# A change to a kernel

A Trainium2 kernel in Tile. Each change is traced through the code before it is run; then its result is given, and at the end why.

## The inputs

From the reference program:

~~~python
D_MODEL = 1024
BATCH = 1
SEQ = 512
DEPTH = 1
POOL_WINDOWS = (2, 4, 8, 16)
N_POOL_GROUPS = len(POOL_WINDOWS)
POOL_WIDTH = D_MODEL
POOL_GROUP = POOL_WIDTH // N_POOL_GROUPS
HEAD_DIM = 64
N_Q_HEADS = D_MODEL // HEAD_DIM
N_KV_HEADS = 2
GQA_GROUP = N_Q_HEADS // N_KV_HEADS
WINDOW = 128
BLOCK = 128
ROPE_DIM = HEAD_DIM // 4
ROPE_THETA = 500000.0
Q_WIDTH = N_Q_HEADS * HEAD_DIM
KV_WIDTH = N_KV_HEADS * HEAD_DIM
D_FF = 2816
CONV_WIDTH = 3
EPS = 1e-6
IN_WIDTH = POOL_WIDTH + Q_WIDTH + 2 * KV_WIDTH + 2 * D_MODEL
N_META = 16
GRID_W = 64
DN_HEADS = 4
DN_HEAD_DIM = 128
DN_WIDTH = DN_HEADS * DN_HEAD_DIM
DN_CHUNK = 64
CONV_W = 5
AT_Q_HEADS = 8
AT_KV_HEADS = 2
AT_HEAD_DIM = 64
AT_WIDTH = AT_Q_HEADS * AT_HEAD_DIM
AT_KV_WIDTH = AT_KV_HEADS * AT_HEAD_DIM
Q_BLOCK = 128
ROPE_THETA_2 = 10000.0
ROPE_AXIS_DIM = AT_HEAD_DIM // 2
D_FF_2 = 4 * D_MODEL
MIX_WIDTH = DN_WIDTH + AT_WIDTH
IN_COLS = 4 * DN_WIDTH + 4 * DN_HEADS + AT_WIDTH + 2 * AT_KV_WIDTH
def setup_inputs(seed=0):
    out = dict(first_inputs(seed))
    for name, value in second_inputs(seed + 1).items():
        if name != "x":
            out[name + "_2"] = value
    return out
def setup_inputs(seed=0):
    import zlib
    import numpy as np
    out = dict(_drawn_inputs(seed))
    spreads = {}
    factors = {'q_norm': 8.0,
     'k_norm': 8.0,
     'sinks': 53.69,
     'conv_b': 3.098,
     'dn_out_norm_2': 11.736,
     'q_norm_2': 24.29,
     'k_norm_2': 24.654,
     'norm_mix_pre_2': 2.869,
     'norm_mix_post_2': 4.116,
     'norm_mlp_pre_2': 15.132,
     'norm_mlp_post_2': 57.929}
    for name, (base, spread) in spreads.items():
        noise = np.random.default_rng([zlib.crc32(name.encode()), seed]).standard_normal(out[name].shape)
        drawn = base * np.exp(spread * noise) if base else spread * noise
        out[name] = __import__('jax').numpy.asarray(drawn.astype(out[name].dtype))
    for name, factor in factors.items():
        out[name] = (out[name] * factor).astype(out[name].dtype)
    return out
~~~

## The kernel

This version passes the check below. Parts that the changes do not touch are left out, as marked.

~~~python
from contextlib import ExitStack
import numpy as np
import concourse.bass as bass
import concourse.tile as tile
from concourse import mybir
F32 = mybir.dt.float32
F32R = mybir.dt.float32r
BF16 = mybir.dt.bfloat16
I32 = mybir.dt.int32
AF = mybir.ActivationFunctionType
ALU = mybir.AluOpType
AX = mybir.AxisListType
PSUM = bass.MemoryType.PSUM
P = 128
D = 1024
NT = 512
NM = 16
KD = D // P
EPS = 1e-6
NEG = -1e30
MAGIC = 0x5F3759DF
WU = 1024
def build(tc, I, O, dbg=None):
    nc = tc.nc
    V, S, G, T = nc.vector, nc.scalar, nc.gpsimd, nc.tensor
    es = ExitStack()
    cst = es.enter_context(tc.tile_pool(name="cst", bufs=1))
    wp = es.enter_context(tc.tile_pool(name="wp", bufs=3))
    act = es.enter_context(tc.tile_pool(name="act", bufs=1))
    dram = es.enter_context(tc.tile_pool(name="dram", bufs=1, space=bass.MemoryType.DRAM))
    sm = es.enter_context(tc.tile_pool(name="sm", bufs=2))
    SLOT = {"X": (8, NT), "Ah": (8, NM + NT), "Al": (8, NM + NT), "acc": (1, NM + NT), "sq": (2, NT), "bc": (1, NM + NT)}
    def at(name, tag, dt=F32, w=NT):
        n, full = SLOT[tag]
# ... lines 35 to 50 stand in the diff
        raw = wp.tile([P, WU], F32, name=f"wr_{name}", tag="wr", bufs=2)
        hi = pool.tile([P, WU], F32R, name=f"wh_{name}", tag="wh", bufs=bufs)
        low = pool.tile([P, WU], F32R, name=f"wl_{name}", tag="wl", bufs=bufs)
        nc.sync.dma_start(raw[:, :n], src)
        S.copy(hi[:, :n], raw[:, :n])
        G.tensor_tensor(low[:, :n], raw[:, :n], hi[:, :n].bitcast(F32), ALU.subtract)
        return hi, low
    def mm3(ps, wh, wl, xh, xl, first, last):
        T.matmul(ps, wl, xh, start=first, stop=False)
        T.matmul(ps, wh, xl, start=False, stop=False)
        T.matmul(ps, wh, xh, start=False, stop=last)
    def split(src, hi, lo, eng=None):
        S.copy(hi, src)
        (eng or V).tensor_tensor(lo, src, hi.bitcast(F32), ALU.subtract)
    def rsqrt(t, n, name, parts=P, fam="", pool=sm):
        hi = pool.tile([P, n], I32, name=f"rqi_{name}", tag=f"rqi{fam}{n}", bufs=2)[:parts]
        y = pool.tile([P, n], F32, name=f"rqy_{name}", tag=f"rqy{fam}{n}", bufs=2)[:parts]
        h = pool.tile([P, n], F32, name=f"rqh_{name}", tag=f"rqh{fam}{n}", bufs=2)[:parts]
        V.tensor_scalar(hi, t.bitcast(I32), 1, None, ALU.logical_shift_right)
        V.tensor_scalar(y.bitcast(I32), hi, -1, MAGIC, ALU.mult, ALU.add)
        for _ in range(3):
# ... lines 72 to 75 left out
    def dump(name, tiles):
        if dbg is not None and name in O:
            for j, t in enumerate(tiles):
                nc.sync.dma_start(O[name][j * t.shape[0]:(j + 1) * t.shape[0]], t)
    def skewed(n, *stages):
        for st in range(n + len(stages) - 1):
            for s, f in enumerate(stages):
                if 0 <= st - s < n:
                    f(st - s)
    at1_es = ExitStack()
    at1 = at1_es.enter_context(tc.tile_pool(name="at1", bufs=1))
# ... lines 87 to 90 left out
    nc.scalar.dma_start(vec, I["vec"])
    nc.scalar.dma_start(pos, I["pos"])
    nc.scalar.dma_start(c1, I["c1"])
    nc.scalar.dma_start(ident, I["ident"])
# ... lines 95 to 106 left out
    def norm_rows(acc, dim, name, meta=False, bc=None, tiles=range(4)):
# ... lines 108 to 110 left out
        ps = bank(f"nr_{name}", "pv")
        for j, c in enumerate(tiles):
            T.matmul(ps[:, j:j + 1], acc[:, o + c * P:o + (c + 1) * P], ones[:, 0:1], start=True, stop=True)
        t = sm.tile([P, n], F32, name=f"nt_{name}", tag=f"nrt{n}")
        if meta:
            V.memset(t[:, nt:n], 1.0)
            T.matmul(ps[:NM, nt:n], acc[:, 0:NM], ones[:, 0:1], start=True, stop=True)
# ... lines 118 to 120 left out
        if bc is None:
            bc = at(f"bc_{name}", "bc", w=o + NT)
        dg = at(f"dg_{name}", "sq", w=nt * P).rearrange("p (c t) -> p c t", c=nt)
        V.tensor_tensor(dg, bcast(ident[:, None, :], [P, nt, P]), bcast(r[:, :nt, None], [P, nt, P]), ALU.mult)
        pb = bank(f"nb_{name}", "pv")
        T.matmul(pb[:, :nt * P], ones, dg.rearrange("p c t -> p (c t)"), start=True, stop=True)
        S.copy(bc[:, o + tiles[0] * P:o + tiles[0] * P + nt * P], pb[:, :nt * P])
        if meta:
            dm = sm.tile([NM, NM], F32, name=f"dm_{name}", tag="dm", bufs=1)
            V.tensor_scalar(dm, ident[:NM, :NM], r[:NM, nt:n], None, ALU.mult)
            pm = bank(f"nm_{name}", "pv")
            T.matmul(pm[:, :NM], ones[:NM, :], dm, start=True, stop=True)
            S.copy(bc[:, :NM], pm[:, :NM])
        return r, bc
    def add_sq(acc, src, name, first, eng=None):
        if first:
            S.activation(acc, src, AF.Square)
            return
        sq = at(f"sq_{name}", "sq", w=src.shape[1])
        S.activation(sq, src, AF.Square)
        (eng or V).tensor_tensor(acc, acc, sq, ALU.add)
    def scaled_split(src, g, hh, hl):
        S.activation(hh, src, AF.Copy, scale=g)
        V.scalar_tensor_tensor(hl, src, g, hh.bitcast(F32), ALU.mult, ALU.subtract)
    def norm_cols(xs, gname, name):
        hs, ls = [], []
        acc = at(f"acc{name}", "acc")
        for k in range(KD):
            hh, hl = at(f"{name}h{k}", "Ah", F32R), at(f"{name}l{k}", "Al", F32R)
            scaled_split(xs[k], vcol(gname, k), hh, hl)
            hs.append(hh)
            ls.append(hl)
            add_sq(acc, xs[k], f"{name}{k}", k == 0)
        return hs, ls, acc
    def proj_cols(w, name, xh, xl, ks=range(KD), tag="mm"):
        wh, wl = wload(w, WU, name)
        ps = bank(f"pc_{name}", tag)
        for j, k in enumerate(ks):
            c = slice(k * P, k * P + P)
            mm3(ps, wh[:, c], wl[:, c], xh[k], xl[k], j == 0, j == KD - 1)
        return ps
    def down(w, n0, nk, unit, name, sh, sl, cols=slice(0, NT), tag="mm"):
        ps = bank(f"dn_{name}", tag)[:, :cols.stop - cols.start]
        for j in range(0, nk, unit):
            m = min(unit, nk - j)
            wh, wl = wload(w[:, (n0 + j) * P:(n0 + j + m) * P], m * P, f"{name}_{j}")
            for jj in range(j, j + m):
                c = slice((jj - j) * P, (jj - j) * P + P)
                mm3(ps, wh[:, c], wl[:, c], sh[jj][:, cols], sl[jj][:, cols], jj == 0, jj == nk - 1)
# ... lines 170 to 173 left out
    acc1 = at("acc1", "acc")
    for k in range(KD):
        xt = at(f"x{k}", "X")
        nc.sync.dma_start(xt, I["xT"][:, k])
        hh, hl = at(f"h1h{k}", "Ah", F32R), at(f"h1l{k}", "Al", F32R)
        scaled_split(xt, vcol("attn_norm", k), hh, hl)
        h1h.append(hh)
        h1l.append(hl)
# ... lines 182 to 205 left out
    def proj_q(cb):
        pss = [bank(f"pq{cb}_{i}", ("mm", "mm", "mm", "pv")[i]) for i in range(4)]
        for kq in range(4):
            wh, wl = wload(I["w_qkv"][cb * 4 + kq], WU, f"qkv{cb}_{kq}")
            for kk in range(2):
                k = kq * 2 + kk
                c = slice(kk * NT, kk * NT + NT)
                for i in range(4):
                    t = slice(i * P, i * P + P)
                    mm3(pss[i], h1h[k][:, t], h1l[k][:, t], wh[:, c], wl[:, c], k == 0, k == KD - 1)
        for i in range(4):
            S.activation(zq[cb][i], pss[i], AF.Copy, scale=r1[:, i:i + 1])
    def proj_kv():
        pss = [bank(f"pkv{i}", "sstu"[i]) for i in range(4)]
        for kq in range(2):
            wh, wl = wload(I["w_qkv"][8 + kq], WU, f"qkv2_{kq}")
            for kk in range(4):
                k = kq * 4 + kk
                c = slice(kk * 256, kk * 256 + 256)
                for i in range(4):
                    t = slice(i * P, i * P + P)
                    mm3(pss[i][:, :256], h1h[k][:, t], h1l[k][:, t], wh[:, c], wl[:, c], k == 0, k == KD - 1)
        for i in range(4):
            S.activation(zkv[:, i], pss[i][:, :256], AF.Copy, scale=r1[:, i:i + 1])
# ... lines 230 to 236 left out
    def norm_rope(i0, ni, z, nh, w, scale, name):
# ... lines 238 to 242 left out
        ss = sm.tile([P, 8], F32, name=f"ss{name}", tag="ss")
# ... lines 244 to 286 left out
    tc.cur_priority = prio0 + 100000
# ... lines 288 to 290 left out
    prio1 = tc.cur_priority
    tc.cur_priority = prio0
    qst, prob = {}, {}
    items = [(i, kv) for kv in range(2) for i in range(4)]
    def a1_q(n):
# ... lines 296 to 298 left out
        for g in range(2):
# ... lines 300 to 305 left out
            qst[n].append(t)
    def a1_s(n):
# ... lines 308 to 313 left out
        st = sm.tile([P, 5, 8], F32, name=f"st{i}_{kv}", tag="st")
        mx, ng, es_, dn, rc = (st[:, j] for j in range(5))
        hs = slice(kv * 8, kv * 8 + 8)
        for hp in range(4):
            ps = bank(f"s{i}_{kv}_{hp}", "s")
            for j in range(2):
                h = hp * 2 + j
# ... lines 321 to 324 left out
            for j in range(2):
                h = hp * 2 + j
# ... lines 327 to 339 left out
    def a1_v(n):
# ... lines 341 to 343 left out
        pv = bank(f"pv{i}_{kv}", "pv")
        kts = [0, 1] if i else [1]
        m, last = 0, len(kts) * 2 * 3 - 1
        for kt in kts:
            tok = i - 1 + kt
            c = (kt - k0) * P
            for par in range(2):
                ps = bank(f"pt{i}_{kv}_{kt}_{par}", "tu")
# ... lines 352 to 355 left out
                split(ps, ph, pl)
                a = kv * 128 + 64 - 64 * par
                vh, vl = vph[:, tok, a:a + 128], vpl[:, tok, a:a + 128]
                for l, r in ((vl, ph), (vh, pl), (vh, ph)):
                    T.matmul(pv, l, r, start=m == 0, stop=m == last)
                    m += 1
        g = gat[kv][:, :, i * P:i * P + P]
        V.scalar_tensor_tensor(g, g, 1.0, pv.rearrange("p (t q) -> p t q", t=4), ALU.add, ALU.mult)
    skewed(8, a1_q, a1_s, a1_v)
    prio2 = tc.cur_priority
    tc.cur_priority = prio1
    ap_ = []
    wph = None
    for g in range(4):
        pdh, pdl = [], []
        for t in (2 * g, 2 * g + 1):
            ps = proj_cols(I["w_u"][t], f"u{t}", h1h, h1l)
            u = at1.tile([P, 16 + NT], F32, name=f"pu{t}", tag="pu", bufs=3)
            G.memset(u[:, :16], 0.0)
# ... lines 375 to 377 left out
            while w < (2 << g):
                s2 = at1.tile([P, 16 + NT], F32, name=f"ps{t}_{w}", tag="pu", bufs=3)
                G.tensor_tensor(s2[:, w:], s[:, w:], s[:, :16 + NT - w], ALU.add)
                if 2 * w < (2 << g):
                    G.memset(s2[:, :w], 0.0)
                s = s2
                w *= 2
            pd = at(f"pd{t}", "sq")
# ... lines 386 to 390 left out
            hl = at1.tile([P, NT], F32R, name=f"pdl{t}", tag="pdl", bufs=2)
            split(pd, hh, hl)
            pdh.append(hh)
            pdl.append(hl)
        if g % 2 == 0:
            wph, wpl = wload(I["w_pool"][g // 2], WU, f"wp{g}")
        ths = []
        for t in (2 * g, 2 * g + 1):
            ths.append(at1.tile([P, NT], F32, name=f"th{t}", tag="th", bufs=2))
            gate(t, ths[-1])
        for d in range(2):
# ... lines 402 to 406 left out
            a = at(f"ap{t}", "X")
            S.activation(a, ps, AF.Copy, scale=hps[:, t:t + 1])
            V.scalar_tensor_tensor(a, ths[d], 1.0, a, ALU.add, ALU.mult)
            ap_.append(a)
    tc.cur_priority = max(tc.cur_priority, prio2)
    mh, ml = [], []
    for t in range(8):
        V.tensor_tensor(ap_[t], ap_[t], gat[t // 4][:, t % 4], ALU.add)
        hh, hl = at(f"mh{t}", "Ah", F32R), at(f"ml{t}", "Al", F32R)
        split(ap_[t], hh, hl)
        mh.append(hh)
        ml.append(hl)
    at1_es.close()
    x1 = []
    for t in range(8):
        ps = proj_cols(I["w_out"][t], f"wo{t}", mh, ml)
        xt = at(f"xr{t}", "X")
        nc.sync.dma_start(xt, I["xT"][:, t])
        V.tensor_tensor(xt, ps, xt, ALU.add)
        x1.append(xt)
    dump("x1", x1)
    f1_es = ExitStack()
    f1 = f1_es.enter_context(tc.tile_pool(name="f1", bufs=1))
# ... lines 430 to 433 left out
    def up_conv(t):
        nup[0] += 1
        ps = proj_cols(I["w_up"][t], f"up{t}", h2h, h2l, tag=("mm", "s", "mm", "t", "mm", "s", "u")[nup[0] % 7])
# ... lines 437 to 444 left out
    for hf in range(2):
        sh, sl = [], []
        for j in range(11):
# ... lines 448 to 454 left out
            hh = f1.tile([P, NT], F32R, name=f"fh{t}", tag="fh", bufs=11)
            hl = f1.tile([P, NT], F32R, name=f"fl{t}", tag="fl", bufs=11)
            split(th, hh, hl, G)
            sh.append(hh)
            sl.append(hl)
        for t in range(8):
            ps = down(I["w_down"][t], hf * 11, 11, 6, f"wd{hf}_{t}", sh, sl)
            V.tensor_tensor(x1[t], ps, x1[t], ALU.add)
    f1_es.close()
    x2 = x1
    dump("x2", x2)
    if dbg == "b1":
        bank_es[0].close()
        es.close()
        return
    x2d = dram.tile([8, P, NT], F32, name="x2d")
# ... lines 471 to 477 stand in the diff
    a2 = a_es.enter_context(tc.tile_pool(name="a2", bufs=1))
    c2 = dp.tile([P, 656], F32, name="c2")
    nc.scalar.dma_start(c2, I["c2"])
    mask = [c2[:, d * P:d * P + P] for d in range(2)]
    tab = c2[:, 256:512].rearrange("p (i a) -> p i a", i=4)
    wqk2 = c2[:, 512:640].rearrange("p (h d) -> p h d", d=64)
    a_log, dt_b = c2[:, 640:648], c2[:, 648:656]
    zero = dp.tile([P, 1], F32, name="zero")
    G.memset(zero, 0.0)
    mt = a2.tile([P, 8, NM], F32, name="mt")
    nc.scalar.dma_start(mt, I["metaT"])
    accm = at("acc_m", "acc", w=NM + NT)
    msq = at("msq", "sq", w=P).rearrange("p (t k) -> p t k", k=8)
    S.activation(msq.rearrange("p t k -> p k t"), mt, AF.Square)
    V.tensor_reduce(accm[:, 0:NM], msq, AX.X, ALU.add)
    uh, ul = [], []
    for k in range(KD):
        g = vcol("norm_mix_pre", k)
        hh, hl = at(f"uh{k}", "Ah", F32R, NM + NT), at(f"ul{k}", "Al", F32R, NM + NT)
        scaled_split(mt[:, k], g, hh[:, :NM], hl[:, :NM])
        scaled_split(x2[k], g, hh[:, NM:], hl[:, NM:])
        uh.append(hh)
        ul.append(hl)
# ... lines 501 to 504 left out
    def proj_rows2(kvp):
        ncol = 256 if kvp else 512
        kper = WU // ncol
        tl = toks if kvp else toks[:4]
        pss = [bank(f"pa{kvp}_{i}", "sssu"[i] if kvp else ("mm", "mm", "mm", "u")[i]) for i in range(4)]
        if kvp:
            pss.append(bank("pa_m", "pv"))
        for kq in range(KD // kper):
            wh, wl = wload(I["w_aqkv"][4 * kvp + kq], WU, f"aqkv{kvp}_{kq}")
            for kk in range(kper):
                k = kq * kper + kk
                c = slice(kk * ncol, kk * ncol + ncol)
                for i, (t0, n) in enumerate(tl):
                    t = slice(t0, t0 + n)
                    mm3(pss[i][:n, :ncol], uh[k][:, t], ul[k][:, t], wh[:, c], wl[:, c], k == 0, k == KD - 1)
        for i, (t0, n) in enumerate(tl):
            S.activation(akv[:n, i] if kvp else aq[i][:n, :ncol], pss[i][:n, :ncol], AF.Copy, scale=ru[:n, i:i + 1])
    kh2 = [dp.tile([P, NM + NT], F32R, name=f"kh2{kv}", tag="k2", bufs=4) for kv in range(2)]
    kl2 = [dp.tile([P, NM + NT], F32R, name=f"kl2{kv}", tag="k2", bufs=4) for kv in range(2)]
    v2 = dp.tile([P, 5, 320], F32, name="v2")
    for a in (0, 128, 256):
        G.memset(v2[:, :, a:a + 64], 0.0)
    def norm_rope2(E, pool, i0, ni, z, n, nh, w, scale, name):
# ... lines 528 to 532 left out
        ss = sm.tile([P, 8], F32, name=f"ss2{name}", tag="ss")[:n, :m]
        V.tensor_reduce(ss, q0, AX.X, ALU.add)
        V.tensor_scalar(ss, ss, 1.0 / 64, EPS, ALU.mult, ALU.add)
        r = rsqrt(ss, m, f"2{name}", parts=n)
# ... lines 537 to 540 left out
        if i0 is None:
# ... lines 542 to 558 left out
    def kv_prep2():
# ... lines 560 to 564 left out
        for kv in range(2):
# ... lines 566 to 568 left out
            split(ps, kh2[kv][:, :NT], kl2[kv][:, :NT])
# ... lines 570 to 572 left out
        for kv in range(2):
            split(ps[:, kv * NM:kv * NM + NM], kh2[kv][:, NT:], kl2[kv][:, NT:])
    def proj528(w, name, M=P, tags=("mm", "mm")):
        wh, wl = wload(w, 8 * M, name)
        out = []
        for a in range(2):
            ps = bank(f"pd{a}_{name}", tags[a])[:M, :264]
            t = slice(a * 264, a * 264 + 264)
            for k in range(KD):
                c = slice(k * M, k * M + M)
                mm3(ps, wh[:, c], wl[:, c], uh[k][:, t], ul[k][:, t], k == 0, k == KD - 1)
            out.append(ps)
        return out
    kT, vt, qT = {}, {}, {}
    ktm = dp.tile([NM, 4, P], F32, name="ktm")
    vtm = dp.tile([NM, 4, P], F32, name="vtm")
    cv, rows = {}, {}
    dns = [(h, w) for h in range(4) for w in "kqv"]
    DT = [("mm", "mm"), ("mm", "s"), ("mm", "mm"), ("s", "mm")]
    def dn_conv(n):
# ... lines 593 to 596 left out
        pa, pb = proj528(I["w_dn"][t], name, tags=DT[n % 4])
        u = a2.tile([P, 532], F32, name=f"cu_{name}", tag="cu", bufs=2)
        for a in (0, 530):
            V.memset(u[:, a:a + 2], 0.0)
        V.tensor_tensor(u[:, 2:266], pa, rubc[:, :264], ALU.mult)
        V.tensor_tensor(u[:, 266:530], pb, rubc[:, 264:], ALU.mult)
# ... lines 603 to 610 left out
    def dn_rows(n):
# ... lines 612 to 615 left out
        if w == "v":
# ... lines 617 to 620 left out
            pm = bank(f"trm_{name}", "pv")
            T.transpose(pm[:NM, :P], y[:, :NM], ident)
            vt[h] = dp.tile([P, 4, P], F32, name=f"vt{h}", tag="vt", bufs=4)
# ... lines 624 to 626 left out
        pss = []
        t = sm.tile([P, 9], F32, name=f"l2_{name}", tag="l2")
        for a, y, o in ((0, cv[n - 1], NM), (4, cv[n], 0)):
# ... lines 630 to 632 left out
            sq = at(f"lq_{name}{a}", "sq")
            S.activation(sq, ps, AF.Square)
            V.tensor_reduce(t[:, a:a + 4], sq.rearrange("p (c d) -> p c d", c=4), AX.X, ALU.add)
            pss.append(ps.rearrange("p (c d) -> p c d", c=4))
        pm = bank(f"trm_{name}", "pv")
# ... lines 638 to 640 left out
        S.activation(sq[:NM, :P], pm[:NM, :P], AF.Square, accum_out=t[:NM, 8:9])
# ... lines 642 to 645 left out
        V.tensor_tensor(d[:, 0], pss[0], bcast(r[:, :4, None], [P, 4, P]), ALU.mult)
        V.tensor_tensor(d[:, 1], pss[1], bcast(r[:, 4:8, None], [P, 4, P]), ALU.mult)
        V.tensor_scalar(ktm[:, h], ktm[:, h], r[:NM, 8:9], None, ALU.mult)
        rows[h] = d
    def dn_back(n):
# ... lines 651 to 653 left out
        kT[h] = dp.tile([P, NM + NT], F32, name=f"kT{h}", tag="kT", bufs=4)
        qT[h] = dp.tile([P, NT], F32, name=f"qT{h}", tag="qT", bufs=4)
        for a in range(2):
            ps = bank(f"fr_{a}{h}", "pv")
# ... lines 658 to 668 left out
    pa, pb = proj528(I["w_ab"], "ab", M=16)
# ... lines 670 to 732 left out
    def a2_scores(m):
# ... lines 734 to 737 left out
        st = sm.tile([P, 4, 2], F32, name=f"st2{m}", tag="st2")
# ... lines 739 to 753 left out
    def a2_norm(m):
        sb, st = sb2[m]
# ... lines 756 to 758 left out
    def a2_values(m):
        n, par = divmod(m, 2)
        i, kv = items2[n]
        sb, st = sb2[m]
        if par == 0:
            pv2[n] = bank(f"pv2{n}", "pv")[:, :256]
        pv = pv2[n]
# ... lines 766 to 776 left out
    def a2_out(m):
        n, par = divmod(m, 2)
        if par:
            i, kv = items2[n]
            S.copy(aq[i][:, kv * 256:kv * 256 + 256], pv2[n])
    def a2_step(st):
        ps, pv = (list(a2_scores(st)) if st < 16 else []), (list(a2_values(st - 1)) if st else [])
        for k in range(5):
            for g in (ps, pv):
                if k < len(g):
                    g[k]()
        if st < 16:
            a2_norm(st)
        if st:
            a2_out(st - 1)
    def c4(t):
        return t.rearrange("p (c i) -> p c i", c=4)
    identb = dp.tile([P, P], BF16, name="identb")
    maskb = dp.tile([P, 2, P], BF16, name="maskb")
# ... lines 796 to 798 left out
    def g_diag(h, d, t):
        G.tensor_tensor(c4(t), bcast(ident[:, None, :], [P, 4, P]), bcast(gc[:, d, :, h:h + 1], [P, 4, P]), ALU.mult)
        gdt[h, d] = t
    for h in range(3):
        for d in range(2):
            g_diag(h, d, at(f"gd{h}_{d}", "X") if h < 2 else dp.tile([P, NT], F32, name=f"gd{h}_{d}", tag="dg", bufs=2))
    aq = [at(f"aq{i}", "X") for i in range(4)]
    proj_rows2(0)
    def silu_z(h):
        ps = proj_cols(I["w_dn"][12 + h], f"z{h}", [u[:, NM:] for u in uh], [u[:, NM:] for u in ul])
        z = a2.tile([P, NT], F32, name=f"sz{h}", tag="sz", bufs=1)
        V.tensor_tensor(z, ps, rubc[:, NM:], ALU.mult)
        th = at(f"zt{h}", "sq")
# ... lines 812 to 818 left out
    prio3 = tc.cur_priority
    tc.cur_priority = prio3 + A2P
    a2_q(0)
    for st in range(17):
        if st % 2 == 0 and st < 14:
            a2_q(st // 2 + 1)
        a2_step(st)
    tc.cur_priority = prio3
    a_es.close()
    d_es = ExitStack()
    d2 = d_es.enter_context(tc.tile_pool(name="d2", bufs=1))
    c3 = d2.tile([P, 920], F32, name="c3")
    nc.scalar.dma_start(c3, I["c3"])
# ... lines 832 to 835 left out
    esel = [wp.tile([P, 8, P], F32R, name=f"esel{a}", tag="wh", bufs=3) for a in range(2)]
# ... lines 837 to 839 left out
    gl = dp.tile([P, 2, 4, 4], F32, name="gl")
    ew = d2.tile([P, 2, 4, 4], F32, name="ew")
    egl = d2.tile([P, 2, 4, 4], F32, name="egl")
    bew = d2.tile([P, 2, 4, 4], F32, name="bew")
    mT, qkd, X, Y, SS = {}, {}, {}, {}, {}
    def cb(t):
# ... lines 846 to 848 left out
    xc = [d2.tile([P, NI[d], 16], F32, name=f"xc{d}") for d in range(2)]
    gram = {}
    def g_mm(h):
        pk, pq = bank(f"kk{h}", "mm"), bank(f"kq{h}", "mm")
        for c in range(4):
            s, sk = slice(c * P, c * P + P), slice(NM + c * P, NM + c * P + P)
            T.matmul(pk[:, s], kT[h][:, sk], kT[h][:, sk], start=True, stop=True)
            T.matmul(pq[:, s], kT[h][:, sk], qT[h][:, s], start=True, stop=True)
        gram[h] = pk, pq
    def g_decay(h, d):
        nm = f"{h}_{d}"
        if h > 2:
            g_diag(h, d, dp.tile([P, NT], F32, name=f"gd{nm}", tag="dg", bufs=2))
        pg = bank(f"gb{nm}", "u" if h and d == 0 else "mm")
# ... lines 863 to 866 left out
        em = at(f"mT{nm}", "Al")
# ... lines 868 to 872 left out
    def g_dir(h, d):
        pk, pq = gram[h]
        nm = f"{h}_{d}"
        m_ = mT[h, d]
        qk_ = at(f"qkd{nm}", "Ah")
# ... lines 878 to 882 left out
        cx = d2.tile([P, NT], F32, name=f"cx{nm}", tag="cx", bufs=4)
        G.tensor_tensor(cb(cx), cb(m_), bcast(dmask[:, None, :, None], [P, 4, 8, 16]), ALU.mult)
        V.tensor_reduce(cc[d][:, h * 4:h * 4 + 4], cx.rearrange("p (c b i) -> p c i b", c=4, b=8), AX.X, ALU.add)
    def meta_chunk():
# ... lines 887 to 889 left out
        for h in range(4):
            T.matmul(pm[:NM, h * NM:h * NM + NM], kT[h][:, :NM], kT[h][:, :NM], start=True, stop=True)
# ... lines 892 to 906 left out
    ewm = d2.tile([NM, 8], F32, name="ewm")
# ... lines 908 to 920 left out
    def subst_split(d):
# ... lines 922 to 924 left out
        split(cc[d], ch, cl)
# ... lines 926 to 930 left out
    def subst_row(s, d):
        j, ni = order[d][s], NI[d]
        ch, cl = chl[d]
        pr = bank(f"ar{d}_{j}", "mm")[:, :ni * 16]
# ... lines 935 to 940 left out
    def subst_step(s, d):
        j = order[d][s]
        pt, sx = sub[d]
        V.tensor_tensor(pt[:, :, :s], xc[d][:, :, rng[d][j]], arj[d, s], ALU.mult)
        V.tensor_reduce(sx, pt[:, :, :s], AX.X, ALU.add)
        V.tensor_scalar(xc[d][:, :, j], sx, -1.0, d16[:, j:j + 1], ALU.mult, ALU.add)
    for j in (14, 1, 13, 2, 12, 3, 11, 4, 10, 5, 9, 6, 8, 7, 15, 0):
        S.activation(esel[j // 8][:, j % 8], blk1, AF.Copy, scale=d16[:, j:j + 1])
    for d in range(2):
        subst_split(d)
    for s in range(1, 17):
        for d in range(2):
            if s < 16:
                subst_row(s, d)
            if s > 1:
                subst_step(s - 1, d)
    V.tensor_tensor(ew, gl, gc, ALU.subtract)
    S.activation(ew, ew, AF.Exp)
    S.activation(egl, gl, AF.Exp)
    V.tensor_tensor(bew, ew, beta[:, :4].rearrange("p c (d h) -> p d c h", d=2), ALU.mult)
    s_es.close()
    d4 = d_es.enter_context(tc.tile_pool(name="d4", bufs=1))
    def k_rows(hp):
        kts = d2.tile([P, 2, NT], F32, name=f"kts{hp}", **({"tag": "x", "bufs": 2} if hp else {}))
        for h in (2 * hp, 2 * hp + 1):
            pt = bank(f"kr{h}", "u")
            for c in range(4):
                T.transpose(pt[:, c * P:c * P + P], kT[h][:, NM + c * P:NM + c * P + P], ident)
# ... lines 969 to 977 stand in the diff
        T.transpose(pt[:NM, :NM], xc[0][:NM, 16 + a], ident[:NM, :NM])
        ym = d2.tile([NM, NM], F32, name=f"ym{h}_{d}", tag="ym", bufs=4)
        V.tensor_copy(ym, pt[:NM, :NM])
        T.matmul(pt[:NM, 128:256], ym, vtm[:, h], start=True, stop=True)
# ... lines 982 to 988 stand in the diff
        for d in range(2):
            X[h, d] = x_[:, d]
            G.tensor_tensor(cb(X[h, d]), bcast(xc[d][:, h * 4:h * 4 + 4, None, :], [P, 4, 8, 16]),
                            bcast(dmask[:, None, :, None], [P, 4, 8, 16]), ALU.mult)
    def inv_t(h, d, first):
        x_ = X[h, d]
        if first:
            Y[h, d] = at(f"Y{h}_{d}", "X" if h < 2 else "Al")
        pt = bank(f"yt{h}_{d}", tag4(h, d))
        for c in range(4):
            s = slice(c * P, c * P + P)
            T.transpose(pt[:, s], x_[:, s], ident)
        S.copy(Y[h, d], pt)
    bts = {}
    def inv_b(h, d, l):
        nm = f"{h}_{d}_{l}"
        al = d2.tile([P, NT], F32, name=f"al{nm}", tag="cx", bufs=4)
        G.tensor_tensor(c4(al), c4(mT[h, d]), bcast(mlev[d][l][:, None, :], [P, 4, P]), ALU.mult)
        pb = bank(f"lb{nm}", tag4(h, d))
        for c in range(4):
            s = slice(c * P, c * P + P)
            T.matmul(pb[:, s], al[:, s], X[h, d][:, s], start=True, stop=True)
        bt = at(f"bt{nm}", "sq")
        S.copy(bt, pb)
        bts[h, d] = bt
    def inv_x(h, d, l):
        x_, y_, bt = X[h, d], Y[h, d], bts[h, d]
        px = bank(f"lx{h}_{d}_{l}", tag4(h, d))
        for c in range(4):
            s = slice(c * P, c * P + P)
            if l < 2:
                T.matmul(px[:, s], y_[:, s], bt[:, s], start=True, stop=True)
            else:
                T.matmul(px[:, s], bt[:, s], y_[:, s], start=True, stop=True)
        t = x_ if l < 2 else y_
        V.tensor_tensor(t, t, px, ALU.subtract)
    csl = {"r": dp.tile([P, 4, P], F32, name="csr", tag="dg", bufs=2), "vn": dp.tile([P, 4, P], F32, name="csv", tag="dg", bufs=2),
           "w": d4.tile([P, 3, P], F32, name="csw"), "o": d4.tile([P, 4, P], F32, name="cso")}
# ... lines 1027 to 1030 left out
    def chain(h, d, st, pa, pb):
        c = st if d == 0 else 3 - st
        s = slice(c * P, c * P + P)
        s_ = SS[h, d]
        qa, qb = (p_[:, (h % 2 * 2 + d) * P:(h % 2 * 2 + d) * P + P] for p_ in (pa, pb))
        T.matmul(qa, kT[h][:, NM + c * P:NM + c * P + P], s_, start=True, stop=True)
        r_ = slot("r")
        V.scalar_tensor_tensor(r_, qa, egn[:, d, c, h:h + 1], vt[h][:, c], ALU.mult, ALU.add)
        T.matmul(qb, qT[h][:, s], s_, start=True, stop=True)
        o = O_[h][:, s]
        t = o if st < 2 else slot("o")
        S.activation(t, qb, AF.Copy, scale=egc[:, d, c, h:h + 1])
        if st > 1:
            G.tensor_tensor(o, o, t, ALU.add)
        T.matmul(qa, Y[h, d][:, s], r_, start=True, stop=True)
        vn = slot("vn")
        S.activation(vn, qa, AF.Copy, scale=beta[:, c, d * 4 + h:d * 4 + h + 1])
        if st < 3:
            w_ = slot("w")
            V.tensor_scalar(w_, qa, bew[:, d, c, h:h + 1], None, ALU.mult)
            T.matmul(qa, kt[h][:, s], w_, start=True, stop=True)
            V.scalar_tensor_tensor(s_, s_, egl[:, d, c, h:h + 1], qa, ALU.mult, ALU.add)
        T.matmul(qb, qkd[h, d][:, s], vn, start=True, stop=True)
        t = slot("o")
        S.copy(t, qb)
        G.tensor_tensor(o, o, t, ALU.add)
    mixh, mixl, zt = [None] * 8, [None] * 8, {}
    def finish(hp, cs):
# ... lines 1059 to 1072 stand in the diff
        for hh in range(2):
            h = 2 * hp + hh
            z = zt[h, cs == OUTER]
            V.scalar_tensor_tensor(z, pt[:, hh], vcol("dn_out_norm", 0), z, ALU.mult, ALU.mult)
            split(z, c4(mixh[h])[:, cs], c4(mixl[h])[:, cs], G)
        if dbg is not None and "dn" in O:
            for hh in range(2):
                h = 2 * hp + hh
                nc.sync.dma_start(c4(O["dn"][h * P:h * P + P])[:, cs], zt[h, cs == OUTER])
    OUTER, INNER = slice(0, 4, 3), slice(1, 3)
    def attention_part():
        for t in range(4, 8):
            mixh[t] = d4.tile([P, NT], F32R, name=f"xh{t}")
            mixl[t] = at(f"xl{t}", "Al", F32R)
        for i in range(4):
            for t in range(4):
                split(aq[i][:, t * P:t * P + P], mixh[4 + t][:, i * P:i * P + P], mixl[4 + t][:, i * P:i * P + P], G)
    def inverses(hp):
        ins_ = [(h, d) for h in (2 * hp, 2 * hp + 1) for d in range(2)]
        for h in (2 * hp, 2 * hp + 1):
            inv_start(h)
        for a in ins_:
            inv_t(*a, True)
        for l in range(3):
            for a in ins_:
                inv_b(*a, l)
            for a in ins_:
                inv_x(*a, l)
            if l < 2:
                for a in ins_:
                    inv_t(*a, False)
        return ins_
    for h in range(4):
# ... lines 1106 to 1126 stand in the diff
            zt[a, j] = zt[a, j].rearrange("p (c i) -> p c i", c=2)
            nc.sync.dma_start(zt[a, j], c4(szd[a])[:, cs])
        mixh[a] = dp.tile([P, NM + NT], F32R, name=f"xh{a}", tag="k2", bufs=4)[:, :NT]
# ... lines 1130 to 1168 stand in the diff
    for t in range(8):
        nc.sync.dma_start(h3[t], x2d[t])
    def mix_norm(i):
        for hv in range(2):
            S.activation(at(f"mq{i}_{hv}", "bc"), pss[i][hv], AF.Square, scale=D ** -0.5, accum_out=ssm[:, i, hv:hv + 1])
        t = dp.tile([P, 1], F32, name=f"ms{i}", tag="ms", bufs=2)
        V.scalar_tensor_tensor(t, ssm[:, i, 0:1], EPS, ssm[:, i, 1:2], ALU.add, ALU.add)
        r = rsqrt(t, 1, f"m{i}", fam="m", pool=dp)
# ... lines 1177 to 1183 stand in the diff
                x = h3[hv * 4 + j][:, i * P:i * P + P]
                V.scalar_tensor_tensor(x, pt[:, j * P:j * P + P], vcol("norm_mix_post", hv * 4 + j), x, ALU.mult, ALU.add)
# ... lines 1186 to 1202 stand in the diff
    f_es = ExitStack()
    f2 = f_es.enter_context(tc.tile_pool(name="f2", bufs=1))
    KH, PASSES = 14, ((0, 14, 2), (14, 13, 2), (27, 5, 5))
    gpost = f2.tile([P, D], F32, name="gpost")
    nc.scalar.dma_start(gpost, I["gpost"])
    sh, sl = {}, {}
    def relu2(t, ps):
        s_ = f2.tile([P, NT], F32, name=f"s2_{t}", tag="s2", bufs=2)
        S.activation(s_, ps, AF.Relu)
        S.activation(s_, s_, AF.Square)
        sh[t] = f2.tile([P, NT], F32R, name=f"s2h{t}", tag="s2h", bufs=KH)
        sl[t] = f2.tile([P, NT], F32R, name=f"s2l{t}", tag="s2l", bufs=KH)
        split(s_, sh[t], sl[t])
    wts = [wload(I["w_up2"][t], WU, f"up2{t}") for t in range(3)]
    pss = [bank(f"up2{t}", "s") for t in range(3)]
    for cs in (INNER, OUTER):
        for (wh, wl), ps in zip(wts, pss):
            for k in range(KD):
                w = slice(k * P, k * P + P)
                mm3(c4(ps)[:, cs], wh[:, w], wl[:, w], c4(uh[k])[:, cs], c4(ul[k])[:, cs], k == 0 and cs == INNER, k == KD - 1 and cs == OUTER)
    for t in range(3):
        relu2(t, pss[t])
    set_banks("ps3", mm=8)
# ... lines 1226 to 1228 left out
    def h3_rows(i, hv):
        ps = bank(f"h3r{i}_{hv}")
        for t in range(4):
            T.transpose(ps[:, t * P:t * P + P], h3[hv * 4 + t][:, i * P:i * P + P], ident)
        c = slice(hv * NT, hv * NT + NT)
        S.copy(h3r[:, i, c], ps)
        S.activation(at(f"h3q{i}_{hv}", "sq"), ps, AF.Square, accum_out=sm4[:, i, hv:hv + 1])
    fo = f2.tile([P, 4, D], F32, name="fo")
    ssf = f2.tile([P, 4, 2], F32, name="ssf")
    def finish_rows(i, hv, ps):
        c = cols2[hv]
        V.tensor_tensor(fo[:, i, c], ps, fo[:, i, c], ALU.add)
        S.activation(at(f"foq{i}_{hv}", "sq"), fo[:, i, c], AF.Square, scale=D ** -0.5, accum_out=ssf[:, i, hv:hv + 1])
        (V if i == 3 and hv else G).tensor_tensor(fo[:, i, c], fo[:, i, c], gpost[:, c], ALU.mult)
        if hv == 0:
# ... lines 1244 to 1247 left out
        for c in cols2:
            V.scalar_tensor_tensor(h3r[:, i, c], fo[:, i, c], r, h3r[:, i, c], ALU.mult, ALU.add)
            nc.sync.dma_start(O["out"][i][:, c], h3r[:, i, c])
    for p_, (k0, nk, kl) in enumerate(PASSES):
        def wdown(j):
            return wload(I["w_down2"][k0 + j], WU, f"wd2{p_}_{j}", *((f2, 2) if p_ == 2 and j < 2 else ()))
        ws = [wdown(j) for j in range(2)] if p_ == 2 else []
        for t in range(k0, k0 + nk):
            if t > 2:
                relu2(t, proj_cols(I["w_up2"][t], f"up2{t}", uh, ul))
# ... lines 1258 to 1264 left out
        pss = [[bank(f"wd2{p_}_{i}_{hv}", "mm") for hv in range(2)] for i in range(4)]
        def part(w, j, i, hv):
            t, c = slice(i * P, i * P + P), cols2[hv]
            mm3(pss[i][hv], sh[k0 + j][:, t], sl[k0 + j][:, t], w[0][:, c], w[1][:, c], j == 0, j == nk - 1)
        for j in range(nk):
            if j >= len(ws):
                ws.append(wdown(j))
            if j < nk - kl:
                for i in range(4):
                    for hv in range(2):
                        part(ws[j], j, i, hv)
        for i in range(4):
            for hv in range(2):
                for j in range(nk - kl, nk):
                    part(ws[j], j, i, hv)
                f_ = fo[:, i, cols2[hv]]
                if p_ == 0:
                    S.copy(f_, pss[i][hv])
                elif p_ == 1:
                    V.tensor_tensor(f_, pss[i][hv], f_, ALU.add)
                else:
                    finish_rows(i, hv, pss[i][hv])
# ... lines 1287 to 1291 left out
A2P = 100000
FIN = 0
def two_pi_parts():
    x = 2 * np.pi
    out = []
    for _ in range(4):
# ... lines 1298 to 1302 left out
        out.append(float(p))
        x -= p
    out.append(float(np.float32(x)))
# ... lines 1306 to 1323 left out
def layout(inp):
# ... lines 1325 to 1352 left out
    for cb in range(2):
        wc = w[:, 1024 + cb * 512:1024 + cb * 512 + 512].reshape(4, 2, P, 512)
        units.append(wc.transpose(0, 2, 1, 3).reshape(4, P, 1024))
    wc = w[:, 2048:2304].reshape(2, 4, P, 256)
    units.append(wc.transpose(0, 2, 1, 3).reshape(2, P, 1024))
# ... lines 1358 to 1360 left out
    wp = inp["w_pool"][0].reshape(4, 2, P, 2, P).transpose(0, 3, 2, 1, 4)
    A["w_pool"] = np.ascontiguousarray(wp.reshape(2, 4, P, 256).transpose(0, 2, 1, 3).reshape(2, P, 1024))
# ... lines 1363 to 1372 left out
    A["w_out2"] = np.ascontiguousarray(inp["w_out_2"][0].reshape(8, P, D))
# ... lines 1374 to 1378 left out
    for d in range(2):
        for l in (16, 32, 64):
            lo_, up_ = (i, j) if d == 0 else (j, i)
            ms.append((i // (2 * l) == j // (2 * l)) & (lo_ // l % 2 == 0) & (up_ // l % 2 == 1))
# ... lines 1383 to 1390 left out
    bc = np.broadcast_to
# ... lines 1392 to 1397 left out
def kernel(**inputs):
# ... lines 1399 to 1402 left out
    I = {k[3:]: nc.dram_tensor(k, a.shape, mybir.dt.from_np(a.dtype), kind="ExternalInput").ap() for k, a in arrays.items()}
    O = {"out": nc.dram_tensor("out_0", (4, P, D), F32, kind="ExternalOutput").ap()}
# ... lines 1405 to 1408 left out
~~~

## The check

Each version is built for the chip and then run in the instruction-level simulator with its race detector on. The run must end, and the outputs must be finite and agree with the reference within bounds. A version can fail by a data race, a semaphore race, a deadlock, NaN or inf, wrong values, a read of memory that it has not written, or a refusal by the build. The simulator fills memory that was never written with NaN and refuses most reads of bytes that still belong to an earlier tile. Tile gives a tile its slot at its first write; tiles of one tag take their slots in the order in which the code first writes them, while other ready work may be reordered; a deadlock over slots is found when the kernel is built. The race detector takes semaphore waits and drains, with what follows from them, as order. Queue order serves between TensorE's matmuls and transposes, except in the row-tile case below; on another engine it does not order a compute instruction's write after an earlier compute instruction's read, whatever the distance. It also counts as data races, when nothing orders them, two engines on one PSUM bank and 32-partition quadrant, reads included; two matmuls from different row tiles of one tiling mode into one bank and quadrant; and two Pool instructions in which different Q7 cores both read or both write the same 16 partitions, the cores being counted from each operand's start partition. A wait on an engine's compute instruction covers its earlier compute instructions. Most reads of SBUF or PSUM bytes last written under another tensor's name are refused, padding included.

## Change 1, to the kernel above

~~~diff
--- before.py
+++ after.py
@@ -35,16 +35,17 @@
         return act.tile([P, full], dt, name=name, tag=tag, bufs=n)[:, :w]
     banks = {}
     bank_es = [ExitStack()]
-    turn = [0]
+    turn = {}
     def set_banks(name, **n):
         bank_es[0].close()
         bank_es[0] = ExitStack()
         banks["pool"] = bank_es[0].enter_context(tc.tile_pool(name=name, bufs=1, space=PSUM))
         banks["n"] = n
     def bank(name, tag="mm"):
-        if len(tag) == 2 and tag not in banks["n"]:
-            turn[0] += 1
-            tag = tag[turn[0] % 2]
+        if tag not in banks["n"]:
+            tag = "abc" if tag == "mm" else tag
+            turn[tag] = turn.get(tag, 0) + 1
+            tag = tag[turn[tag] % len(tag)]
         return banks["pool"].tile([P, 512], F32, name=name, tag=tag, bufs=banks["n"][tag])
     set_banks("ps1", mm=3, u=1, s=2, t=1, pv=1)
     def wload(src, n, name, pool=wp, bufs=3):
@@ -471,7 +472,7 @@
     szd = dram.tile([4, P, NT], F32, name="szd")
     for t in range(8):
         nc.sync.dma_start(x2d[t], x2[t])
-    set_banks("ps2", mm=3, u=1, s=3, pv=1)
+    set_banks("ps2", a=1, b=1, c=1, u=1, s=3, pv=1)
     p_es = ExitStack()
     dp = p_es.enter_context(tc.tile_pool(name="dp", bufs=1))
     a_es = ExitStack()
@@ -969,9 +970,9 @@
             kt[h] = kts[:, h % 2]
             S.copy(kt[h], pt)
     def tag4(h, d):
-        return ("mm", "mm", "mm", "u")[h % 2 * 2 + d]
+        return ("abcu", "abab")[h // 2][h % 2 * 2 + d]
     O_ = {}
-    ssl = d4.tile([P, 8, P], F32, name="ssl")
+    ssl = [at(f"ssl{d}", t).rearrange("p (h v) -> p h v", h=4) for d, t in enumerate(("acc", "bc"))]
     def meta_state(h, d):
         a = d * 4 + h
         pt = bank(f"mx{h}_{d}", tag4(h, d))
@@ -982,7 +983,7 @@
         um = d2.tile([NM, P], F32, name=f"um{h}_{d}", tag="um", bufs=2)
         V.tensor_scalar(um, pt[:NM, 128:256], ewm[:, a:a + 1], None, ALU.mult)
         T.matmul(pt[:, 256:384], ktm[:, h], um, start=True, stop=True)
-        SS[h, d] = ssl[:, a]
+        SS[h, d] = ssl[d][:, h]
         S.copy(SS[h, d], pt[:, 256:384])
     def inv_start(h):
         x_ = d2.tile([P, 2, NT], F32, name=f"X{h}", tag="x", bufs=2)
@@ -1059,14 +1060,14 @@
         nm = f"{hp}_{cs.start}"
         hc = [(hh, c) for hh in range(2) for c in range(2)]
         o_ = [c4(O_[2 * hp + hh])[:, cs][:, c] for hh, c in hc]
-        sq = at(f"oq{nm}", "bc").rearrange("p (a i) -> p a i", a=4)
+        sq = at(f"oq{nm}", "sq").rearrange("p (a i) -> p a i", a=4)
         t = sm.tile([P, 4], F32, name=f"os{nm}", tag="os")
         for a in range(4):
             S.activation(sq[:, a], o_[a], AF.Square, scale=P ** -0.5, accum_out=t[:, a:a + 1])
         V.tensor_scalar(t, t, EPS, None, ALU.add)
         r = rsqrt(t, 4, f"o{nm}", fam="o")
         V.tensor_scalar(r, r, 0.5, None, ALU.mult)
-        pt = bank(f"ot{nm}", "u").rearrange("p (h c i) -> p h c i", h=2, c=2)
+        pt = bank(f"ot{nm}", "a").rearrange("p (h c i) -> p h c i", h=2, c=2)
         for a, (hh, c) in enumerate(hc):
             S.activation(o_[a], o_[a], AF.Copy, scale=r[:, a:a + 1])
             T.transpose(pt[:, hh, c], o_[a], ident)
@@ -1106,21 +1107,15 @@
         for d in range(2):
             meta_state(h, d)
     k_rows(0)
+    for h in range(2):
+        O_[h] = d4.tile([P, NT], F32, name=f"O{h}")
     inverses(0)
     inverses(1)
     k_rows(1)
-    for h in range(4):
+    z2 = d2.tile([P, 2, 2, 256], F32, name="zz", tag="x", bufs=2)
+    for h in range(2, 4):
         O_[h] = d2.tile([P, NT], F32, name=f"O{h}", tag="cx", bufs=4)
-    prio4 = tc.cur_priority
-    tc.cur_priority = prio4 + A2P
-    attention_part()
-    if dbg is not None and "at" in O:
-        for t in range(4):
-            for i in range(4):
-                nc.sync.dma_start(O["at"][t * P:t * P + P, i * P:i * P + P], aq[i][:, t * P:t * P + P])
-    tc.cur_priority = prio4
     h3 = [at(f"h3{t}", "X") for t in range(8)]
-    z2 = d2.tile([P, 2, 2, 256], F32, name="zz", tag="x", bufs=2)
     for a in range(4):
         for j, cs in enumerate((INNER, OUTER)):
             zt[a, j] = z2[:, a, j] if a < 2 else dp.tile([P, 256], F32, name=f"zz{a}_{j}", tag="p2", bufs=4)
@@ -1130,39 +1125,57 @@
     for a in range(2):
         xl = dp.tile([P, 2, NM + NT], F32R, name=f"xl{a}", tag="sb2", bufs=2)
         mixl[2 * a], mixl[2 * a + 1] = xl[:, 0, :NT], xl[:, 1, :NT]
+    def chain_step(hp, st, pa, pb):
+        pa, pb = bank(f"ca{hp}_{st}", pa), bank(f"cb{hp}_{st}", pb)
+        for h in (2 * hp, 2 * hp + 1):
+            for d in range(2):
+                chain(h, d, st, pa, pb)
     for st in range(4):
-        pa = [bank(f"ca{hp}_{st}") for hp in range(2)]
-        pb = [bank(f"cb{hp}_{st}", ("mm", "u")[hp]) for hp in range(2)]
-        for h in range(4):
-            for d in range(2):
-                chain(h, d, st, pa[h // 2], pb[h // 2])
-        if st > 1:
-            for hp in range(2):
-                finish(hp, INNER if st == 2 else OUTER)
+        chain_step(0, st, "c", "u")
+    finish(0, INNER)
+    finish(0, OUTER)
     order2 = (1, 2, 0, 3)
-    atags = {1: "ss", 2: ("s", "pv"), 0: ("mm", "mm"), 3: ("mm", "u")}
-    pss = {i: [bank(f"wo2{i}_{hv}", atags[i][hv]) for hv in range(2)] for i in order2}
+    atags = {1: "ss", 2: ("s", "pv"), 0: "cu", 3: "ba"}
     cols2 = [slice(0, NT), slice(NT, D)]
-    nmm = {i: 0 for i in range(4)}
-    def wout2(k):
-        if k in (3, 7):
-            raw = wp.tile([P, WU], F32, name=f"wr_wo2{k}", tag="wr", bufs=2)
+    pss, nmm = {}, {i: 0 for i in range(4)}
+    def wout2(k, tags=None, name=""):
+        if tags:
+            raw = wp.tile([P, WU], F32, name=f"wr_wo2{k}{name}", tag="wr", bufs=2)
             nc.sync.dma_start(raw, I["w_out2"][k])
-            tag, w = ("kT", NM + NT) if k == 7 else ("qT", NT)
-            out = [[], []]
-            for c in cols2:
-                hi, lo = (dp.tile([P, w], F32R, name=f"w{x}_wo2{k}_{c.start}", tag=tag, bufs=4)[:, :NT] for x in "hl")
-                split(raw[:, c], hi, lo, G)
-                out[0].append(hi)
-                out[1].append(lo)
+            out = [[dp.tile([P, w], F32R, name=f"w{x}_wo2{k}{name}_{c.start}", tag=t, bufs=4)[:, :NT] for c in cols2]
+                   for x, t, w in (("h", "kT", NM + NT), ("l", "qT", NT))]
+            for j, c in enumerate(cols2):
+                split(raw[:, c], out[0][j], out[1][j], G)
             return out
-        wh, wl = wload(I["w_out2"][k], WU, f"wo2{k}")
+        wh, wl = wload(I["w_out2"][k], WU, f"wo2{k}{name}")
         return [[w[:, c] for c in cols2] for w in (wh, wl)]
     def mix_mm(w, k, i):
+        if i not in pss:
+            pss[i] = [bank(f"wo2{i}_{hv}", atags[i][hv]) for hv in range(2)]
         t = slice(i * P, i * P + P)
         for hv in range(2):
             mm3(pss[i][hv], mixh[k][:, t], mixl[k][:, t], w[0][hv], w[1][hv], nmm[i] == 0, nmm[i] == 7)
         nmm[i] += 1
+    prio4 = tc.cur_priority
+    tc.cur_priority = prio4 + A2P
+    attention_part()
+    if dbg is not None and "at" in O:
+        for t in range(4):
+            for i in range(4):
+                nc.sync.dma_start(O["at"][t * P:t * P + P, i * P:i * P + P], aq[i][:, t * P:t * P + P])
+    for k in (4, 5, 6, 7, 0, 1):
+        w1 = wout2(k)
+        for i in (1, 2):
+            mix_mm(w1, k, i)
+    w2 = wout2(2, True)
+    w3 = wout2(3)
+    prio5 = tc.cur_priority
+    tc.cur_priority = prio4
+    for st in range(4):
+        chain_step(1, st, "bc"[st % 2], "au"[st % 2])
+        if st > 1:
+            finish(1, INNER if st == 2 else OUTER)
+    tc.cur_priority = max(tc.cur_priority, prio5)
     ssm = dp.tile([P, 4, 2], F32, name="ssm")
     uh = [at(f"h4h{t}", "Ah", F32R) for t in range(8)]
     ul = [at(f"h4l{t}", "Al", F32R) for t in range(8)]
@@ -1177,7 +1190,7 @@
         for hv in range(2):
             m = at(f"mr{i}_{hv}", "sq")
             S.activation(m, pss[i][hv], AF.Copy, scale=r)
-            pt = bank(f"mt{i}_{hv}", "s" if i in (1, 2) else "mm")
+            pt = bank(f"mt{i}_{hv}", "s" if i in (1, 2) else "cu")
             for j in range(4):
                 T.transpose(pt[:, j * P:j * P + P], m[:, j * P:j * P + P], ident)
             for j in range(4):
@@ -1186,17 +1199,23 @@
     def mlp_in(cs):
         for t in range(8):
             scaled_split(c4(h3[t])[:, cs], vcol("norm_mlp_pre", t), c4(uh[t])[:, cs], c4(ul[t])[:, cs])
-    for k in range(4, 8):
-        w = wout2(k)
-        for i in order2:
+    for i in (1, 2):
+        mix_mm(w2, 2, i)
+        mix_mm(w3, 3, i)
+        mix_norm(i)
+    mlp_in(INNER)
+    for i in (0, 3):
+        mix_mm(w1, 1, i)
+    for k in (4, 5, 6, 7, 0):
+        w = wout2(k, k == 5, "b")
+        for i in (0, 3):
             mix_mm(w, k, i)
-    ws = [wout2(k) for k in range(4)]
-    for i in order2:
-        for k in range(4):
-            mix_mm(ws[k], k, i)
+    w3 = wout2(3, None, "b")
+    for i in (0, 3):
+        mix_mm(w2, 2, i)
+        mix_mm(w3, 3, i)
         mix_norm(i)
-        if i in (2, 3):
-            mlp_in(INNER if i == 2 else OUTER)
+    mlp_in(OUTER)
     dump("h3", h3)
     d_es.close()
     p_es.close()
~~~

### Trace

1. Hunks in order.
 - `bank()`: a tag absent from `banks["n"]` now rotates over its letters, and "mm" becomes "abc".
 - ps2: `mm=3` becomes a=1, b=1, c=1.
 - `tag4`: ("abcu", "abab")[h // 2].
 - `ssl`: moves from a d4 tile to the `act` slots "acc" and "bc".
 - `finish`: its squares go to "sq" and its PSUM tile to "a".
 - O_[0] and O_[1] move to d4; O_[2] and O_[3] stay in "cx"; `z2` moves.
 - Chains: hp 0 runs first, then attention split and part of w_out2 at late priority, then hp 1.
 - `wout2` takes tags; `pss` becomes lazy.
 - `mix_norm`: its tile for i = 0, 3 uses "cu".
 - The mixing loop is split into rows 1, 2 and then rows 0, 3, with some weights reloaded.

2. Bank count. ps2 has 1+1+1+1+3+1 = 8 banks, the full PSUM. ps1 still names "mm", and "tu" there rotates between t and u. ps3 names "mm" with 8. Every two-letter tag printed for ps2 ("mm", "cu") resolves to existing letters, and "pv" is in the dictionary. This builds.

3. Space and shape of `ssl`. "acc" and "bc" hold 528 fp32 and `w` defaults to 512, so "p (h v)" with h=4 gives v=128, the shape that `SS[h, d]` needs. The old `ssl` took 8*128*4 = 4096 bytes of d4, and O0 and O1 add 2*2048 = 4096, so d4 does not grow. Later `mq` tiles want "bc"; all chains precede them in the code, so they wait for the release. Each half is written by `S.copy(SS[h, d], ...)` before a chain reads it.

4. Rotation against held banks. `proj_rows2(0)` holds three "mm" tiles, which rotate to three different letters; the fourth is u. `proj528` holds two in a row, also different. `g_mm` holds pk and pq while `g_decay` asks for "mm": if g_mm(0) comes first, a second decay would land on pk's bank. The calls are in left-out lines, so nothing is decided here.

5. The inverse for hp = 0. `inverses` runs `inv_b` for all four (h, d), then `inv_x` for all four. `inv_b` takes `pb = bank(..., tag4(h, d))` and copies it to `bt = at(..., "sq")`, where SLOT gives "sq" two slots. Tags are a, b, c, u.
 - lb0_0 in a is copied to sq slot 0, and a is free.
 - lb0_1 in b is copied to sq slot 1, and b is free.
 - lb1_0 in c and lb1_1 in u are computed, but their copies must wait for a "sq" slot.
 - inv_x(0,0) takes px in a, which is free, and reads bt0_0. That frees an sq slot, so lb1_0 can be copied. inv_x(0,1) does the same through b.
 This half progresses, provided that waiting work is overtaken by ready work.

6. The inverse for hp = 1, with tags a, b, a, b. Is there still a free bank for px?
 - lb2_0 in a goes to bt2_0 in one sq slot, and a is free.
 - lb2_1 in b goes to bt2_1 in the other sq slot, and b is free.
 - lb3_0 is the next tile first written in a, and takes it. Its `S.copy(bt, pb)` needs a third "sq" slot.
 - lb3_1 takes b, and its copy needs an sq slot after bt3_0.
 - The sq slots are released only when the matmuls of `inv_x(2,0)` and `inv_x(2,1)` have read bt2_0 and bt2_1.
 - Those matmuls write lx2_0 in `tag4(2,0)` = "a" and lx2_1 in `tag4(2,1)` = "b". Bank a is held by lb3_0 until its copy, and b by lb3_1.
 The cycle is: copy of lb3_0 waits for sq; sq waits for inv_x(2,0); inv_x(2,0) waits for a; a waits for the copy of lb3_0. The b side closes in the same way.

7. Can reordering escape it? lx2_0 could go before lb3_0 only if tiles of one tag could be first written out of code order. Within "a" the code order is lb2_0, lb3_0, lx2_0; within "sq" it is bt2_0, bt2_1, bt3_0, bt3_1. Both are fixed. Priority does not matter: whatever other work runs, the a and sq requests stand in this order. Even if lb3_0 has not been written yet, lx2_0 must stand behind it.

8. Comparison with the code before. Its tags were mm, mm, mm, u with three mm slots. lb3_0 held one mm and lb3_1 held u, so two mm slots were free for lx2_0 and lx2_1. The passing code's slack came from those slots. In step 5 banks a and b play that part; with "abab" there is none.

9. Sizes in the cycle. `at` ends in `act.tile(..., tag=tag, bufs=n)`, with n = 2 from `"sq": (2, NT)`; a=1 and b=1 come from `set_banks`. `inv_b`, `inv_x` and `inverses` are printed whole, so no left-out line bears on them.

10. Remaining places.
 - `mix_norm(0)`: the first "cu" tile falls on u, which pss[0][1] holds. Its reader, the activation into mr0_1, has the second sq slot and does not depend on the transpose, so it can run.
 - `mlp_in(INNER)`: ul[4..7] wait for xl4..7, read by the mixing of rows 0 and 3. Those matmuls need nothing from `mlp_in`.
 - kT/qT: w2 follows the hp 0 chains and takes two slots; 5b takes the two that the hp 1 chains free.
 - `nmm` reaches 8 for every row: 4, 5, 6, 7, 0, 1, 2, 3 for rows 1, 2 and 1, 4, 5, 6, 7, 0, 2, 3 for rows 0, 3.

11. Weighing. The slot cycle in `inverses(1)`, level 0, holds on every schedule and is found while the kernel is built, before any simulated access. Step 4 could only give a deadlock earlier. The forecast is a deadlock over PSUM banks a and b against the two "sq" slots.

Verdict before the run: it deadlocks (chance of passing: 4 in 100).

### Result

The version deadlocked.

~~~text
DeadlockException: Deadlock detected!
Tile wr_wo21_10541 (needed by I-10544, InstDMACopy from kernel.py::55) is waiting for a slot of tag 'wr' of pool 'wp' (bufs=2); all of that tag's slots are held by wr_wo20_10523, wr_wo27_10505.
Tile wh_wo27_10506 (needed by I-10509, InstTensorCopy from kernel.py::56) is waiting for a slot of tag 'wh' of pool 'wp' (bufs=3); all of that tag's slots are held by wh_wo24_10448, wh_wo25_10470, wh_wo26_10488.
Tile h30_10111 (needed by I-10862, InstDMACopy from kernel.py::1183) is waiting for a slot of tag 'X' of pool 'act' (bufs=8); all of that tag's slots are held by Y0_0_9577, Y0_1_9584, Y1_0_9591, Y1_1_9598, aq0_6332, aq1_6333, aq2_6334, aq3_6335.
Tile kr3_10102 (needed by I-10103, InstMatmult from kernel.py::969) is waiting for a slot of tag 'u' of pool 'ps2' (bufs=1); all of that tag's slots are held by kr2_10096.
Tile kts1_10095 (needed by I-10101, InstTensorCopy from kernel.py::971) is waiting for a slot of tag 'x' of pool 'd2' (bufs=2); all of that tag's slots are held by X2_9833, X3_9836.
Tile bt3_0_0_9892 (needed by I-9893, InstTensorCopy from kernel.py::1013) is waiting for a slot of tag 'sq' of pool 'act' (bufs=2); all of that tag's slots are held by bt2_0_0_9874, bt2_1_0_9883.
Tile lx2_0_0_9903 (needed by I-9904, InstMatmult from kernel.py::1021) is waiting for a slot of tag 'a' of pool 'ps2' (bufs=1); all of that tag's slots are held by lb3_0_0_9887.
Tile lx2_1_0_9909 (needed by I-9910, InstMatmult from kernel.py::1021) is waiting for a slot of tag 'b' of pool 'ps2' (bufs=1); all of that tag's slots are held by lb3_1_0_9896.
Tile al2_0_2_10035 (needed by I-10036, InstTensorTensor from kernel.py::1007) is waiting for a slot of tag 'cx' of pool 'd2' (bufs=4); all of that tag's slots are held by al2_0_1_9951, al2_1_1_9960, al3_0_1_9969, al3_1_1_9978.
[cut]
~~~

## Trying a fix

Step 6 found it. The message has bt3_0_0 waiting for "sq", held by bt2_0_0 and bt2_1_0, while lx2_0_0 and lx2_1_0 wait behind lb3_0_0 and lb3_1_0 in "a" and "b". A repair must place h = 2's `inv_x` before h = 3's `inv_b`.

~~~diff
--- before.py
+++ after.py
@@ -1096,8 +1096,9 @@
             inv_t(*a, True)
         for l in range(3):
-            for a in ins_:
-                inv_b(*a, l)
-            for a in ins_:
-                inv_x(*a, l)
+            for pair in (ins_[:2], ins_[2:]):
+                for a in pair:
+                    inv_b(*a, l)
+                for a in pair:
+                    inv_x(*a, l)
             if l < 2:
                 for a in ins_:
~~~

Each pair now fills two "sq" slots, empties a and b, and runs both `inv_x` before the next pair asks for either. The arithmetic is unchanged, and no tile or byte is added. The other printed waits appear to follow from this cycle. The risk is a second deadlock or race in the split w_out2 mixing or the moved state, which the build never reached; the slot orders recounted there close. Chance of passing: 82 in 100.

The patched version passed the check.

The pass confirms the cure, not each of the other printed waits; the patched version was not run on a chip. The cause's "A repair must place" is too strong: four "sq" slots would also break the cycle. The forecast's "which the build never reached" is false for the w_out2 loads, since wr_wo27 held a slot, and for the writes of `ssl` for h = 0, 2 and 3: `meta_state` makes them from banks a and b, which lb3_0 and lb3_1 could take only afterwards. One wait remains: kr2 holds u until kts1 gets the slot of X2 or X3, so no cb0 tile of the hp 0 chains can be written before `inverses(1)` has made its last read of one of the two.

## Why change 1 failed

The deciding rule is that tiles of one tag take slots in the order of their first writes in the code; it comes from the description of the check and holds for "sq" and for each bank. Before change 1, the three "mm" slots behind the tags of `tag4` protected the loop: the consumer still had a bank while the producers waited.

On a chip. The build stops while the instructions are being ordered, so no program exists and nothing reaches a chip.

On a chip. The build stops while the instructions are being ordered, so no program exists and nothing reaches a chip.

The trace in hindsight. The forecast was right, by the right cause; steps 6 and 7 decided it. Step 4 left a doubt about `g_mm` banks on left-out lines; the build got as far as ordering `inverses(1)`, and the patched version passed, so that doubt stopped nothing. Step 10 did not mention that `h3 = [at(f"h3{t}", "X") for t in range(8)]` now stands ahead of `attention_part()`. Slots are taken at the later DMA writes, and the patched version passed with the line there.

To carry over. When a pool tag is split into single-slot tags or its slots are reassigned, walk each produce-all-then-consume-all loop with every tag's slot count together, and check that the slots of the consumer's output tag are not all held by producers waiting for a slot which that consumer frees.
